# A change to a kernel

A Trainium2 kernel in Tile. Each change is traced through the code before it is run; then its result is given, and at the end why.

## The inputs

From the reference program:

~~~python
D_MODEL = 1024
BATCH = 1
SEQ = 512
DEPTH = 2
N_META = 16
N_A = DEPTH // 2
N_B = DEPTH - N_A
N_HEADS = 8
HEAD_DIM = D_MODEL // N_HEADS
D_FF = 2816
CONV_WIDTH = 3
BLOCK = 128
PAD = (-N_META) % BLOCK
LN_EPS = 1e-5
DEEPNORM_ALPHA = (2 * DEPTH) ** 0.25
DEEPNORM_BETA = (8 * DEPTH) ** -0.25
NEG_INF = -1e30
kernel_name = "yoco_shortconv_fox_macaron_deepnorm"
_drawn_inputs = setup_inputs
def setup_inputs(seed: int = 0) -> dict:
    key = jax.random.key(seed)
    ks = jax.random.split(key, 20)
    f32 = jnp.float32
    def nrm(k, shape, scale):
        return jax.random.normal(k, shape, f32) * scale
    d_s = D_MODEL ** -0.5
    f_s = D_FF ** -0.5
    x = nrm(ks[0], (BATCH, SEQ, D_MODEL), 1.0)
    meta = nrm(ks[1], (N_META, D_MODEL), 1.0)
    ffn1_wg = nrm(ks[2], (DEPTH, D_MODEL, D_FF), d_s)
    ffn1_wu = nrm(ks[3], (DEPTH, D_MODEL, D_FF), d_s)
    ffn1_wd = nrm(ks[4], (DEPTH, D_FF, D_MODEL), f_s * DEEPNORM_BETA)
    ffn2_wg = nrm(ks[5], (DEPTH, D_MODEL, D_FF), d_s)
    ffn2_wu = nrm(ks[6], (DEPTH, D_MODEL, D_FF), d_s)
    ffn2_wd = nrm(ks[7], (DEPTH, D_FF, D_MODEL), f_s * DEEPNORM_BETA)
    ln_gain = 1.0 + nrm(ks[8], (DEPTH, 3, D_MODEL), 0.02)
    ln_bias = nrm(ks[9], (DEPTH, 3, D_MODEL), 0.02)
    conv_w_in = nrm(ks[10], (N_A, D_MODEL, 3 * D_MODEL), d_s)
    conv_w = nrm(ks[11], (N_A, CONV_WIDTH, D_MODEL), CONV_WIDTH ** -0.5)
    conv_w_out = nrm(ks[12], (N_A, D_MODEL, D_MODEL), d_s * DEEPNORM_BETA)
    w_k = nrm(ks[13], (D_MODEL, D_MODEL), d_s)
    w_v = nrm(ks[14], (D_MODEL, D_MODEL), d_s * DEEPNORM_BETA)
    w_f = nrm(ks[15], (D_MODEL, N_HEADS), d_s * 0.5)
    kv_w = jnp.concatenate([w_k, w_v, w_f], axis=1)
    f_bias = 3.0 + nrm(ks[16], (N_HEADS,), 0.5)
    attn_w_q = nrm(ks[17], (N_B, D_MODEL, D_MODEL), d_s)
    attn_w_o = nrm(ks[18], (N_B, D_MODEL, D_MODEL), d_s * DEEPNORM_BETA)
    return {"x": x, "meta": meta,
            "ffn1_wg": ffn1_wg, "ffn1_wu": ffn1_wu, "ffn1_wd": ffn1_wd,
            "ffn2_wg": ffn2_wg, "ffn2_wu": ffn2_wu, "ffn2_wd": ffn2_wd,
            "ln_gain": ln_gain, "ln_bias": ln_bias,
            "conv_w_in": conv_w_in, "conv_w": conv_w, "conv_w_out": conv_w_out,
            "kv_w": kv_w, "f_bias": f_bias,
            "attn_w_q": attn_w_q, "attn_w_o": attn_w_o}
def setup_inputs(seed=0):
    import zlib
    import numpy as np
    out = dict(_drawn_inputs(seed))
    spreads = {}
    factors = {'meta': 10.935, 'f_bias': 26.624, 'attn_w_q': 2.986}
    for name, (base, spread) in spreads.items():
        noise = np.random.default_rng([zlib.crc32(name.encode()), seed]).standard_normal(out[name].shape)
        drawn = base * np.exp(spread * noise) if base else spread * noise
        out[name] = __import__('jax').numpy.asarray(drawn.astype(out[name].dtype))
    for name, factor in factors.items():
        out[name] = (out[name] * factor).astype(out[name].dtype)
    return out
~~~

## The kernel

This version passes the check below. Parts that the changes do not touch are left out, as marked.

~~~python
import math
from contextlib import ExitStack
import concourse.bass as bass
import concourse.tile as tile
from concourse import mybir
from concourse.masks import make_identity
from concourse._compat import with_exitstack
F32 = mybir.dt.float32
F32R = mybir.dt.float32r
I32 = mybir.dt.int32
AF = mybir.ActivationFunctionType
ALU = mybir.AluOpType
AX = mybir.AxisListType
PSUM = bass.MemoryType.PSUM
DRAM = bass.MemoryType.DRAM
P = 128
D = 1024
KD = D // P
S = 512
M = 16
T = S + M
FF = 2816
NF = FF // P
H = 8
DEPTH = 2
ALPHA = (2 * DEPTH) ** 0.25
EPS = 1e-5
NEG = -1e30
QSCALE = 1.0 / math.sqrt(P)
CHUNKS = ((0, 4), (4, 6), (10, 6), (16, 6))
LEAD = 3
LAG = (5, 7)
SOON = 600
AHEAD = 3
SPAN = (((0, 264), (264, 264)), ((16, 256), (272, 256), (16, 512)))
HW = 264
KH = KD // 2
@with_exitstack
def trunk_kernel(
    ctx: ExitStack,
    tc: tile.TileContext,
    x, meta,
    ffn1_wg, ffn1_wu, ffn1_wd, ffn2_wg, ffn2_wu, ffn2_wd,
    ln_gain, ln_bias, conv_w_in, conv_w, conv_w_out, kv_w, f_bias,
    attn_w_q, attn_w_o, out,
):
    nc = tc.nc
    cpool = ctx.enter_context(tc.tile_pool(name="cpool", bufs=1))
    act = ctx.enter_context(tc.tile_pool(name="act", bufs=1))
    xp = ctx.enter_context(tc.tile_pool(name="xp", bufs=14))
    hid = ctx.enter_context(tc.tile_pool(name="hid", bufs=12))
    rawp = ctx.enter_context(tc.tile_pool(name="rawp", bufs=3))
    wp = ctx.enter_context(tc.tile_pool(name="wp", bufs=5))
    gup = ctx.enter_context(tc.tile_pool(name="gup", bufs=8))
    nrm = ctx.enter_context(tc.tile_pool(name="nrm", bufs=1))
    tiny = ctx.enter_context(tc.tile_pool(name="tiny", bufs=2))
    dram = ctx.enter_context(tc.tile_pool(name="dram", bufs=1, space=DRAM))
    psp = ctx.enter_context(tc.tile_pool(name="psp", bufs=8, space=PSUM))
    def psum(name):
        return psp.tile([P, 512], F32, tag="ps", name=name)
    def htile(name, dtype=F32R):
        return hid.tile([P, T], dtype, tag="h", name=name)
    def gtile(name, n=T, dtype=F32):
        return gup.tile([P, T + 2], dtype, tag="g", name=name)[:, :n]
    def xtile(name, dtype=F32R):
        return xp.tile([P, KH, HW], dtype, tag="x", name=name)
    ident = cpool.tile([P, P], F32, name="ident")
    make_identity(nc, ident)
    ones_pre = cpool.tile([P, P], F32R, name="ones_pre")
    nc.gpsimd.memset(ones_pre.bitcast(F32), 1.0 / P)
    ones_all = cpool.tile([P, P], F32, name="ones_all")
    nc.gpsimd.memset(ones_all, 1.0 / D)
    tri = cpool.tile([P, P], F32, name="tri")
# ... lines 74 to 78 left out
    vecs = cpool.tile([P, 120], F32, name="vecs")
    fbias = cpool.tile([H, 1], F32, name="fbias")
    cqT = cpool.tile([P, 4, H], F32, name="cqT")
    y = act.tile([P, KD, T], F32, name="y")
    k_dram = dram.tile([H, P, T], F32, name="k_dram")
    v_dram = dram.tile([H, P, 5 * P], F32, name="v_dram")
    c_dram = dram.tile([H, T], F32, name="c_dram")
    def cols(t, h, layer):
        o, w = SPAN[layer][h]
        return t[:, :, o:o + w]
    def split_w(src, shape, home=None):
        n = math.prod(shape)
        if home:
            wh, wl = (home(t).rearrange("p k c -> p (k c)")[:, :KD * P] for t in ("wh", "wl"))
        else:
            wh = wp.tile([P, KD * P], F32R, tag="wh", name="wh")
            wl = wp.tile([P, KD * P], F32R, tag="wl", name="wl")
        if len(shape) == 3:
            a, b = (t[:, :n].rearrange("p (j k n) -> p j k n", j=shape[0], k=shape[1]) for t in (wh, wl))
        else:
            a, b = (t[:, :n].rearrange("p (k n) -> p k n", k=shape[0]) for t in (wh, wl))
        nc.scalar.copy(a, src)
        nc.vector.tensor_tensor(b, src, a.bitcast(F32), ALU.subtract)
        return a, b
    class Weights:
        def __init__(self, w_ap, r0, kn, c0, n):
            self.a, self.r0, self.kn, self.c0, self.n = w_ap, r0, kn, c0, n
            self.raw, self.got, self.home = {}, {}, {}
        def load(self, m):
            g = m // 2
            if g not in self.raw:
                raw = rawp.tile([P, KD, 256], F32, tag="raw", name="raw")
                self.raw[g] = raw
                c = self.c0 + g * 256
                nc.sync.dma_start(
                    raw[:, :self.kn, :],
                    self.a[self.r0:self.r0 + self.kn * P, c:c + 256].rearrange("(k p) n -> p k n", p=P))
            return self.raw[g]
        def __call__(self, m):
            if m not in self.got:
                raw = self.load(m)
                g = m - m % 2
                if self.kn <= KH:
                    src = raw[:, :self.kn, :].rearrange("p k (j n) -> p j k n", j=2)
                    wh, wl = split_w(src, (2, self.kn, P))
                    for j in range(2):
                        self.got[g + j] = wh[:, j], wl[:, j]
                else:
                    self.got[m] = split_w(
                        raw[:, :self.kn, (m - g) * P:(m - g + 1) * P], (self.kn, P), self.home.get(m))
            return self.got[m]
    class Quads:
        def __init__(self, aps):
            self.aps, self.raws, self.got, self.home = aps, {}, {}, {}
        def load(self, half):
            if half not in self.raws:
                raw = rawp.tile([P, KD, 256], F32, tag="raw", name="raw")
                raw = raw.rearrange("p (j k) n -> p j k n", j=2)
                self.raws[half] = raw
                for j, a in enumerate(self.aps):
                    nc.sync.dma_start(
                        raw[:, j], a[half * KH * P:(half + 1) * KH * P, :].rearrange(
                            "(k p) n -> p k n", p=P))
            return self.raws[half]
        def part(self, m, half):
            return self.load(half)[:, :, :, m * P:(m + 1) * P]
        def sums(self):
            if "s" in self.got:
                return
            s = wp.tile([P, KD * P], F32, tag="ws", bufs=1, name="s")
            s = s.rearrange("p (j k n) -> p j k n", j=2, k=KH)
            self.got["s"] = s
            a11, a21, a22 = self.part(0, 0), self.part(1, 0), self.part(1, 1)
            nc.vector.tensor_tensor(s, a21, a22, ALU.add)
            nc.vector.tensor_tensor(a21, a11, a21, ALU.add)
            nc.vector.tensor_tensor(a11, a11, s, ALU.add)
        def __call__(self, name):
            if name not in self.got:
                if name[0] == "s":
                    self.sums()
                if name == "s4":
                    a12 = self.part(0, 1)
                    nc.vector.tensor_tensor(a12, a12, self.part(0, 0), ALU.add)
                src = {"a11": lambda: self.part(0, 0), "a12": lambda: self.part(0, 1),
                       "a21": lambda: self.part(1, 0), "a22": lambda: self.part(1, 1), "s1": lambda: self.got["s"],
                       "s2": lambda: self.part(0, 0), "s3": lambda: self.part(1, 0),
                       "s4": lambda: self.part(0, 1)}[name]()
                self.got[name] = split_w(src, (2, KH, P), self.home.get(name))
            return self.got[name]
    waiting = []
    def later(n, fn):
        waiting.append([n, fn])
    def tick():
        for entry in waiting:
# ... lines 173 to 177 left out
    def flush():
        while waiting:
            tick()
    def gemms(jobs, ks, start=True, stop=True, chained=False):
        for k in ks:
            for ps, (wh, wl), (rh, rl) in jobs:
                for j, (a, b) in enumerate(((wl, rh), (wh, rl), (wh, rh))):
                    nc.tensor.matmul(
                        ps, lhsT=a[:, k, :], rhs=b(k),
                        start=start and k == ks[0] and j == 0,
                        stop=stop and k == ks[-1] and j == 2, skip_group_check=chained)
                tick()
    def run(units):
        gemms([job for jobs, _ in units for job in jobs], range(KD))
        for _, finish in units:
            finish()
    def split_x(dst_h, dst_l, src32):
        nc.scalar.copy(dst_h, src32)
        nc.vector.tensor_tensor(dst_l, src32, dst_h.bitcast(F32), ALU.subtract)
    class Plain:
        def __init__(self, layer):
            self.layer = layer
            self.q = {}
        def made(self, h, m):
            w = SPAN[self.layer][h][1]
            yv = cols(y, h, self.layer)
            key = (m // KH, h)
            if key not in self.q:
                self.q[key] = xtile("xh"), xtile("xl")
            a, b = self.q[key]
            k = m % KH
            split_x(a[:, k:k + 2, :w], b[:, k:k + 2, :w], yv[:, m:m + 2, :])
        def sums(self):
            pass
        def operands(self, h):
            w = SPAN[self.layer][h][1]
            return tuple(
                (lambda k, i=i: self.q[k // KH, h][i][:, k % KH, :w]) for i in range(2))
    class Mixed:
        def __init__(self, layer):
            self.layer = layer
            self.w = SPAN[layer][0][1]
            self.q = {}
        def tiles(self, name, k):
            if name == "b12":
                for t in ("xh", "xl"):
                    self.q[name, t, k] = htile(t)[:, :2 * self.w].rearrange("p (k c) -> p k c", k=2)
                return tuple(self.q[name, t, k] for t in ("xh", "xl"))
            if name not in self.q:
                self.q[name] = xtile("xh"), xtile("xl")
            return tuple(t[:, k:k + 2, :self.w] for t in self.q[name])
        def part(self, i, j, k):
            return cols(y, j, self.layer)[:, i * KH + k:i * KH + k + 2, :]
        def made(self, h, m):
            i, k = m // KH, m % KH
            split_x(*self.tiles(f"b{i + 1}{h + 1}", k), self.part(i, h, k))
        def sums(self):
            b = self.part
            w = self.w
            new = lambda n: gtile(n, 2 * w).rearrange("p (k c) -> p k c", k=2)
            t = {}
            for k in range(0, KH, 2):
                t1 = new("t1")
                nc.vector.tensor_tensor(t1, b(0, 0, k), b(0, 1, k), ALU.subtract)
                split_x(*self.tiles("t1", k), t1)
            for k in range(0, KH, 2):
                t3, t2 = new("t3"), new("t2")
                nc.vector.tensor_tensor(t3, b(1, 1, k), b(0, 1, k), ALU.subtract)
                nc.vector.scalar_tensor_tensor(t2, b(0, 0, k), -1.0, t3, ALU.mult, ALU.subtract)
                split_x(*self.tiles("t2", k), t2)
                t[k] = t2, t3
            for k in range(0, KH, 2):
                split_x(*self.tiles("t3", k), t[k][1])
            for k in range(0, KH, 2):
                t4, t2 = new("t4"), t[k][0]
                nc.vector.scalar_tensor_tensor(t4, t2, -1.0, b(1, 0, k), ALU.mult, ALU.subtract)
                split_x(*self.tiles("t4", k), t4)
        def __getitem__(self, name):
            if name == "b12":
                return tuple(
                    (lambda k, t=t: self.q["b12", t, k - k % 2][:, k % 2, :]) for t in ("xh", "xl"))
            a, b = self.q[name]
            return (lambda k: a[:, k, :self.w]), (lambda k: b[:, k, :self.w])
# ... lines 261 to 270 left out
    class Norm:
        def __init__(self, layer, i, eps, to):
            self.layer, self.i, self.eps, self.to = layer, i, eps, to
            self.s1, self.s2, self.sq, self.early = {}, {}, {}, {}
        def tmp(self, h, tag, bufs=2):
            w = SPAN[self.layer][h][1]
            return nrm.tile([P, HW], F32, tag=tag, bufs=bufs, name=tag)[:, :w]
        def pre(self, h, scale):
            yv = cols(y, h, self.layer)
            w = yv.shape[2]
            first = nrm.tile([P, HW], F32R, tag="first", bufs=1, name="first")[:, :w]
# ... lines 282 to 298 left out
        def add(self, h, m, gather):
            if h not in self.s2:
                self.early.setdefault(h, []).append((m, gather))
                return
            gather()
            yv = cols(y, h, self.layer)
            if m == 1:
                self.s1[h] = self.tmp(h, "s1")
            sq = self.tmp(h, "sq", 3)
            nc.scalar.activation(sq, yv[:, m, :], AF.Square)
            if m == KD - 1:
                self.sq[h] = sq
                return
            nc.gpsimd.tensor_tensor(
                self.s1[h], yv[:, 0, :] if m == 1 else self.s1[h], yv[:, m, :], ALU.add)
            nc.gpsimd.tensor_tensor(self.s2[h], self.s2[h], sq, ALU.add)
# ... lines 315 to 325 left out
        def finish(self, h, pd, pv):
            yv = cols(y, h, self.layer)
            w = yv.shape[2]
            v = self.tmp(h, "v", 1)
            nc.scalar.activation(v, pd, AF.Square)
            nc.vector.scalar_tensor_tensor(v, pv, self.eps, v, ALU.add, ALU.subtract)
            r, a = self.tmp(h, "r", 1), self.tmp(h, "a", 1)
            rsqrt(v, r, a)
            b = self.tmp(h, "b", 1)
            nc.vector.scalar_tensor_tensor(b, pd, -1.0, r, ALU.mult, ALU.mult)
            rb, bb = (t.unsqueeze(1).broadcast_to([P, 2, w]) for t in (r, b))
            for m in range(0, KD, 2):
                ym = yv[:, m:m + 2, :]
                nc.vector.tensor_tensor(ym, ym, rb, ALU.mult)
                nc.vector.tensor_tensor(ym, ym, bb, ALU.add)
                for j in range(m, m + 2):
                    c = self.i * KD + j
                    nc.scalar.activation(
                        yv[:, j, :], yv[:, j, :], AF.Identity,
                        scale=vecs[:, c:c + 1], bias=vecs[:, 48 + c:49 + c])
                self.to.made(h, m)
    def lagged(n, head, layer, group=1, tail=0):
        seq = [[(m, h) for m in range(g, min(g + group, head))]
               for h in range(2) for g in range(0, head, group)]
        for m in range(head, n):
            seq += [[(m, 0)], [(m, 1)]] if layer == 0 or m >= n - tail else [[(m, 2)]]
        return seq
    def products(seq, w, kn, operands, opened, layer, first=3):
        ks = list(range(kn - 2)) + [kn - 1, kn - 2]
        pss = {}
        def part(m, h, ks, start):
            if start:
                pss[m, h] = psum("pd_")[:, :SPAN[layer][h][1]]
            gemms([(pss[m, h], w(m), operands(h))], ks, start=start, stop=ks[-1] == kn - 2)
        if opened:
            first = 0
        for m, h in seq[:first]:
            part(m, h, ks[:-1], True)
        for n, (m, h) in enumerate(seq):
            if (m, h) in opened:
                pss[m, h] = opened[m, h]
                gemms([(pss[m, h], w(m), operands(h))], [kn - 1], start=False)
            elif n < first:
                part(m, h, ks[-1:], False)
            else:
                part(m, h, ks, True)
            yield (m, h), pss.pop((m, h))
    def down(layer, w, kn, operands, first, norm, scale, opened=None):
        if norm:
            seq = [(m, h) for g in (range(LEAD), range(LEAD, KD)) for h in range(2) for m in g]
        else:
            seq = [mh for g in lagged(KD, 0, layer) for mh in g]
        if opened:
            seq = [(0, 1), (0, 0), (1, 1)] + [mh for mh in seq if mh not in ((0, 1), (0, 0), (1, 1))]
        for (m, h), ps in products(seq, w, kn, operands, opened or {}, layer):
            ym = cols(y, h, layer)[:, m, :]
            if norm and m > 0:
                norm.add(h, m, lambda ym=ym, ps=ps: nc.vector.tensor_tensor(ym, ym, ps, ALU.add))
            elif first:
                nc.vector.scalar_tensor_tensor(ym, ym, scale, ps, ALU.mult, ALU.add)
            else:
                nc.vector.tensor_tensor(ym, ym, ps, ALU.add)
            if norm:
                if m == 0:
                    norm.pre(h, scale if first else None)
                if m == KD - 1:
                    later(LAG[h], lambda h=h: norm.post(h))
    class Unit:
        def __init__(self, quads, xs, outs):
            self.quads, self.xs, self.w = quads, xs, xs.w
            self.outs = outs
            self.t = {}
        def bank(self, name):
            self.t[name] = [psum(f"p{name}{j}")[:, :self.w] for j in range(2)]
        def product(self, bank, left, right, start):
            if start:
                self.bank(bank)
# ... lines 403 to 406 left out
        def out(self, j, m, h):
            if (j, m) not in self.t:
                self.t[j, m] = self.outs[j](m)
            o, w = h * self.w, self.w
            return self.t[j, m][:, o:o + w]
        def p1(self):
            self.product("b", "a11", "b11", True)
            for j in range(2):
                nc.scalar.copy(self.out(j, 0, 0), self.t["b"][j])
        def p2(self):
            self.product("a", "a12", "b21", True)
            for j in range(2):
                o = self.out(j, 0, 0)
                nc.vector.tensor_tensor(o, self.t["a"][j], o, ALU.add)
        def p5(self):
            self.product("c", "s1", "t1", True)
        def p6(self):
            self.product("b", "s2", "t2", False)
            for j in range(2):
                nc.scalar.copy(self.out(j, 0, 1), self.t["b"][j])
        def p7(self):
            self.product("b", "s3", "t3", False)
            for j in range(2):
                o = self.out(j, 1, 1)
                nc.scalar.copy(o, self.t["b"][j])
                nc.vector.scalar_tensor_tensor(
                    o, o, -1.0, self.t["c"][j], ALU.mult, ALU.subtract)
        def p4(self):
            self.product("b", "a22", "t4", False)
        def p3(self):
            self.product("c", "s4", "b22", False)
            for j in range(2):
                o = self.out(j, 0, 1)
                nc.vector.tensor_tensor(o, self.t["c"][j], o, ALU.add)
    class Direct:
        def __init__(self, quads, xs):
            self.quads, self.xs, self.w = quads, xs, xs.w
            quads.home = {"a11": xtile}
        def half(self, h, finish):
            ps = {(j, m): psum(f"pc{j}{m}")[:, :self.w] for m in range(2) for j in range(2)}
            for n in range(2):
                for m in range(2):
                    wh, wl = self.quads(f"a{m + 1}{n + 1}")
                    for j in range(2):
                        gemms([(ps[j, m], (wh[:, j], wl[:, j]), self.xs[f"b{n + 1}{h + 1}"])],
                              range(KH), start=n == 0, stop=n == 1, chained=True)
            for m in range(2):
                finish(m, h, ps[0, m], ps[1, m])
    def run_units(units, finish, direct=None, after=None):
        if direct:
            for h in range(2):
                units[0].half(h, direct)
            if after:
                after(0)
        i0 = int(direct is not None)
        units[i0].p1()
        units[i0].p2()
        for i, u in list(enumerate(units))[i0:]:
            nxt = units[i + 1] if i + 1 < len(units) else None
            u.p5()
            u.p6()
            u.p7()
            if nxt:
                nxt.p1()
            u.p4()
            u.p3()
            finish(i, u)
            if after:
                after(i)
            if nxt:
                nxt.p2()
    def ffn(layer, wg, wu, wd, ln, xs, to, last=None, ready=None, fresh=True):
        norm = Norm(layer, ln, 4 * EPS, to) if not last else None
        o0, w = SPAN[xs.layer][0][0], xs.w
        for c, (f0, fn) in enumerate(CHUNKS):
            hh, hl = {}, {}
            def split_h(j, a, src, hh=hh, hl=hl):
                if j not in hh:
                    hh[j], hl[j] = htile("hh"), htile("hl")
                n = src.shape[1]
                split_x(hh[j][:, o0 + a:o0 + a + n], hl[j][:, o0 + a:o0 + a + n], src)
            def finish(i, u, split_h=split_h):
                g = [u.t[0, m] for m in range(2)]
                v = [u.t[1, m] for m in range(2)]
                nc.scalar.activation(g[1][:, :w], u.t["b"][0], AF.Silu, scale=-1.0)
                nc.scalar.activation(g[1][:, w:2 * w], g[1][:, w:2 * w], AF.Silu)
                nc.vector.scalar_tensor_tensor(
                    g[1][:, :w], u.t["b"][1], -1.0, g[1][:, :w], ALU.mult, ALU.mult)
                nc.vector.tensor_tensor(g[1][:, w:2 * w], g[1][:, w:2 * w], v[1][:, w:2 * w], ALU.mult)
                split_h(2 * i + 1, 0, g[1][:, :2 * w])
                nc.scalar.activation(g[0][:, :2 * w], g[0][:, :2 * w], AF.Silu)
                nc.vector.tensor_tensor(g[0][:, :2 * w], g[0][:, :2 * w], v[0][:, :2 * w], ALU.mult)
                split_h(2 * i, 0, g[0][:, :2 * w])
            def direct(m, h, pg, pu, split_h=split_h):
                sg = gtile("sg", w)
                nc.scalar.activation(sg, pg, AF.Silu)
                nc.vector.tensor_tensor(sg, sg, pu, ALU.mult)
                split_h(m, h * w, sg)
            units = []
            for i in range(fn // 2):
                c0 = (f0 + 2 * i) * P
                q = ready if ready and not (c or i) else Quads([a[:, c0:c0 + 256] for a in (wg, wu)])
                if c or i or not fresh:
                    units.append(Unit(q, xs, [lambda m: gtile("g"), lambda m: gtile("u")]))
                else:
                    units.append(Direct(q, xs))
            run_units(units, finish, direct if fresh and c == 0 else None)
            def operands(h, hh=hh, hl=hl):
                o, w = SPAN[layer][h]
                return (lambda k: hh[k][:, o:o + w]), (lambda k: hl[k][:, o:o + w])
            wts = Weights(wd, f0 * P, fn, 0, KD)
            if last and c == len(CHUNKS) - 1:
                wts.home = {m: xtile for m in range(5, KD)}
                last(wts, fn, operands)
                return
            down(layer, wts, fn, operands, c == 0,
                 norm if c == len(CHUNKS) - 1 else None, 2 * ALPHA)
    ctx.enter_context(tc.manual_schedule(engines={mybir.EngineType.PE}))
    xs0 = Mixed(0)
    first = Quads([a[0][:, :256] for a in (ffn1_wg, ffn1_wu)])
    half = D // 2
    rows = ((0, P), (P, 120), (248, P), (376, P), (504, 8))
    mt = [htile("mt", F32)[:M, :half] for _ in range(2)]
    for j in range(2):
        nc.sync.dma_start(mt[j], meta[:, j * half:(j + 1) * half])
    xt = []
    for i, (r0, n) in enumerate(rows):
        xt.append([htile("xt", F32)[:n, :half] for _ in range(2)])
        for j in range(2):
            nc.sync.dma_start(xt[-1][j], x[0, r0:r0 + n, j * half:(j + 1) * half])
# ... lines 537 to 544 left out
    def turn_x(h):
        c0, w = SPAN[0][h]
        for m in range(KD):
            ps = psum("pt")
            parts = [(mt, M)] if h == 0 else []
            parts += [(xt[i], rows[i][1]) for i in ((0, 1) if h == 0 else (2, 3, 4))]
            o = 0
            for src, n in parts:
                nc.tensor.transpose(
                    out=ps[:, o:o + n], in_=src[m // KH][:, (m % KH) * P:(m % KH + 1) * P],
                    identity=ident[:n, :n])
                o += n
            nc.scalar.copy(y[:, m, c0:c0 + w], ps[:, :w])
            if m % 2:
                xs0.made(h, m - 1)
        if h == 1:
            xs0.sums()
    def turn_vecs():
        ps = psum("pvec")
        nc.tensor.transpose(out=ps[:, :120], in_=vr, identity=ident[:120, :120])
        nc.vector.tensor_copy(vecs, ps[:, :120])
    turn_x(0)
    later(KD, lambda: turn_x(1))
    later(8 * KD, turn_vecs)
    xc = Plain(0)
    ffn(0, ffn1_wg[0], ffn1_wu[0], ffn1_wd[0], 0, xs0, xc, ready=first)
    w_in = [Weights(conv_w_in[0], 0, KD, j * D, KD) for j in range(3)]
    zh, zl = {}, {}
    us = {}
    def ztile(d, i, name):
        if i not in d:
            if i < 6:
                d[i] = htile(name)
            else:
                t = xtile(name).rearrange("p k c -> p (k c)")
                d[6], d[7] = t[:, :T], t[:, T:2 * T]
        return d[i]
    def conv_u(i, h):
        o, w = SPAN[0][h]
        pc, pv = (psum(n)[:, :w] for n in ("pcc", "pcv"))
        def finish():
            if h == 0:
                us[i] = gtile("us", T + 2)
                nc.gpsimd.memset(us[i][:, 0:2], 0.0)
            cs = gtile("cs", w)
            nc.scalar.copy(cs, pc)
            nc.vector.tensor_tensor(us[i][:, 2 + o:2 + o + w], cs, pv, ALU.mult)
        xo = xc.operands(h)
        return [(pc, w_in[1](i), xo), (pv, w_in[2](i), xo)], finish
    def conv_b(i, h):
        o, w = SPAN[0][h]
        pb = psum("pcb")[:, :w]
        def finish():
            u = us[i]
            tap = lambda j: vecs[:, 96 + j * KD + i:96 + j * KD + i + 1]
            z = gtile("z", w)
            nc.scalar.mul(z, u[:, o:o + w], tap(0))
            for j in (1, 2):
                nc.vector.scalar_tensor_tensor(
                    z, u[:, o + j:o + j + w], tap(j), z, ALU.mult, ALU.add)
            nc.vector.tensor_tensor(z, z, pb, ALU.mult)
            split_x(ztile(zh, i, "zh")[:, o:o + w], ztile(zl, i, "zl")[:, o:o + w], z)
        return [(pb, w_in[0](i), xc.operands(h))], finish
    for part, i, h in (
            (conv_u, 0, 0), (conv_u, 1, 0), (conv_b, 0, 0), (conv_u, 0, 1), (conv_b, 0, 1),
            (conv_u, 1, 1), (conv_b, 1, 0), (conv_b, 1, 1)):
        run([part(i, h)])
    for i in range(2, KD):
        for h in range(2):
            run([conv_u(i, h), conv_b(i, h)])
    def z_operands(h):
        o, w = SPAN[0][h]
        return (lambda k: zh[k][:, o:o + w]), (lambda k: zl[k][:, o:o + w])
    xs1 = Mixed(0)
    down(0, Weights(conv_w_out[0], 0, KD, 0, KD), KD, z_operands, True,
         Norm(0, 1, EPS, xs1), ALPHA)
    xs2 = Mixed(0)
    ffn(0, ffn2_wg[0], ffn2_wu[0], ffn2_wd[0], 2, xs1, xs2)
    def turn_v(head, vT):
        vk, vm = gtile("vk", 4 * P), tiny.tile([M, P], F32, tag="vm", name="vm")
        pt = psum("pvt")
        for t in range(4):
            nc.tensor.transpose(
                out=pt[:, t * P:(t + 1) * P], in_=vT[:, t * P:(t + 1) * P], identity=ident)
        nc.vector.tensor_copy(vk, pt)
        pm = psum("pvm")
        nc.tensor.transpose(out=pm[:M, :P], in_=vT[:, 4 * P:T], identity=ident)
        nc.vector.tensor_copy(vm, pm[:M, :P])
        nc.gpsimd.dma_start(
            v_dram[head, :, 0:4 * P].rearrange("p (t d) -> p t d", d=P),
            vk.rearrange("p (t d) -> p t d", d=P))
        nc.gpsimd.dma_start(v_dram[head, 0:M, 4 * P:5 * P], vm)
    def kv_store(i, m, kT, vT):
        head = 2 * i + m
        nc.gpsimd.dma_start(k_dram[head], kT)
        later(KD, lambda: turn_v(head, vT))
    def kv_done(i, u):
        for j in range(2):
            nc.scalar.mul(u.out(j, 1, 0), u.t["b"][j], -1.0)
        for m in range(2):
            kv_store(i, m, u.t[0, m], u.t[1, m])
# ... lines 646 to 648 left out
        for j, ps in enumerate(pss):
# ... lines 650 to 654 left out
    c_keep = nrm.tile([H, T], F32, name="c_keep")
    def gates(i):
        if i != 1:
            return
        fr = tiny.tile([P, KD, H], F32, tag="fr", bufs=1, name="fr")
        nc.gpsimd.dma_start(fr, kv_w[:, 2 * D:2 * D + H].rearrange("(k p) n -> p k n", p=P))
        fh = wp.tile([P, KD * P], F32R, tag="wh", name="fh").rearrange("p (k n) -> p k n", k=KD)
        fl = wp.tile([P, KD * P], F32R, tag="wl", name="fl").rearrange("p (k n) -> p k n", k=KD)
        nc.gpsimd.memset(fh.bitcast(F32), 0.0)
        nc.gpsimd.memset(fl.bitcast(F32), 0.0)
        fn = wp.tile([P, KD * P], F32R, tag="wh", name="fn").rearrange("p (k n) -> p k n", k=KD)
        fm = wp.tile([P, KD * P], F32R, tag="wl", name="fm").rearrange("p (k n) -> p k n", k=KD)
# ... lines 667 to 684 left out
        nc.scalar.activation(e, e, AF.Exp, scale=-1.0)
# ... lines 686 to 688 left out
        nc.vector.tensor_tensor(q2, q, q, ALU.mult)
        nc.vector.tensor_scalar(acc, q2, 1.0 / 17, None, ALU.mult)
        for n in (15, 13, 11, 9, 7, 5, 3):
            nc.vector.scalar_tensor_tensor(acc, acc, 1.0 / n, q2, ALU.add, ALU.mult)
        nc.vector.scalar_tensor_tensor(acc, acc, 1.0, q, ALU.add, ALU.mult)
        nc.vector.tensor_scalar(z, z, 0.0, None, ALU.min)
        nc.vector.scalar_tensor_tensor(z, acc, -2.0, z, ALU.mult, ALU.add)
        nc.vector.memset(e, 1.0)
        nc.vector.tensor_tensor_scan(c_keep, e, z, 0.0, ALU.mult, ALU.add)
        nc.gpsimd.dma_start(c_dram, c_keep)
    kv_units = []
    for i in range(H // 2):
        q = Quads([kv_w[:, j * D + i * 256:j * D + (i + 1) * 256] for j in range(2)])
        kv_units.append(Unit(
            q, xs2, [lambda m: htile("kT", F32), lambda m: htile("vT", F32)])
            if i else Direct(q, xs2))
    run_units(kv_units, kv_done, kv_direct, gates)
    def turn_c():
        for t in range(4):
            pt = psum("pct")
            nc.tensor.transpose(
                out=pt[:, :H], in_=c_keep[:, M + t * P:M + (t + 1) * P], identity=ident[:H, :H])
            nc.vector.tensor_copy(cqT[:, t, :], pt[:, :H])
    later(20 * KD, turn_c)
    xq = Plain(1)
    ffn(1, ffn1_wg[1], ffn1_wu[1], ffn1_wd[1], 3, xs2, xq, fresh=False)
    opened = {}
    o_w = Weights(attn_w_o[0], 0, KD, 0, KD)
    q_w = Weights(attn_w_q[0], 0, KD, 0, H)
    qs, kts, vts, cks, ss, pTs, oh, ol = ({} for _ in range(8))
    def fetch(head):
        kts[head] = gtile("kt")
        nc.sync.dma_start(kts[head], k_dram[head])
        vt, v4 = gtile("vt", 4 * P), tiny.tile([M, P], F32, tag="v4", bufs=4, name="v4")
        vts[head] = vt, v4
        nc.sync.dma_start(
            vt.rearrange("p (t d) -> p t d", d=P),
            v_dram[head, :, 0:4 * P].rearrange("p (t d) -> p t d", d=P))
        nc.sync.dma_start(v4, v_dram[head, 0:M, 4 * P:5 * P])
        cks[head] = gtile("ck")
        nc.sync.dma_start(cks[head], c_dram[head:head + 1, :].broadcast_to([P, T]))
    def project(heads, parts):
        def unit(head, part):
            o, w = SPAN[1][part]
            ps = psum("pq")[:, :w]
            def finish():
                if part == 0:
                    qs[head] = htile("q", F32)
                nc.scalar.mul(qs[head][:, o:o + w], ps, QSCALE)
            return [(ps, q_w(head), xq.operands(part))], finish
        run([unit(head, part) for head in heads for part in parts])
    def scores(head):
# ... lines 741 to 744 left out
        for t in range(4):
# ... lines 746 to 757 left out
            mx = tiny.tile([P, 1], F32, tag="mx", bufs=4, name="mx")
            nc.vector.tensor_reduce(mx, s, AX.X, ALU.max, negate=True)
            sm = tiny.tile([P, 1], F32, tag="sm", bufs=4, name="sm")
# ... lines 761 to 764 left out
    def turn(head):
        pT = [wp.tile([P, KD * P], F32, tag=tag, name="pT").rearrange("p (j q) -> p j q", j=2)
              for tag in ("wh", "wl")]
        for j in range(1, 4):
            nc.gpsimd.memset(pT[j // 2][:, j % 2, j * P - M:j * P], 0.0)
        pE = tiny.tile([M, M], F32, tag="pE", bufs=2, name="pE")
        pm = psum("ppm")
        for t, s in enumerate(ss.pop(head)):
            n = (t + 1) * P
            pt = psum("ppt")
            for j in range(t + 1):
                nc.tensor.transpose(
                    out=pt[:, j * P:(j + 1) * P], in_=s[:, j * P:(j + 1) * P],
                    identity=ident)
            for b in range(0, t + 1, 2):
                c = min(2, t + 1 - b)
                nc.scalar.copy(
                    pT[b // 2][:, 0:c, t * P:n],
                    pt[:, b * P:(b + c) * P].rearrange("p (j q) -> p j q", q=P))
            nc.tensor.transpose(out=pm[:M, t * P:n], in_=s[:, n:n + M], identity=ident)
        for t in range(4):
            q = slice((t + 1) * P - M, (t + 1) * P)
            rest = pE if t == 3 else pT[(t + 1) // 2][:M, (t + 1) % 2, q]
            nc.vector.tensor_copy(rest, pm[:M, q])
        pTs[head] = pT, pE
# ... lines 790 to 797 left out
    def mix(head):
        (pT, pE), (vt, v4) = pTs.pop(head), vts[head]
        po = psum("po")
        for j in range(4):
            q0 = max(0, j * P - M)
            nc.tensor.matmul(
                po[:, q0:S], lhsT=vt[:, j * P:(j + 1) * P], rhs=pT[j // 2][:, j % 2, q0:S],
                start=j == 0, stop=False)
        nc.tensor.matmul(po[:, S - M:S], lhsT=v4, rhs=pE, start=False, stop=True)
        split_x(otile(oh, head, "oh")[:, M:], otile(ol, head, "ol")[:, M:], po)
    def o_operands(h):
        o, w = SPAN[1][h]
        return (lambda k: oh[k][:, o:o + w]), (lambda k: ol[k][:, o:o + w])
    def ahead(ks):
        for m in range(AHEAD):
            if ks[0] == 0:
                opened[m, 0] = psum("po_")[:, :SPAN[1][0][1]]
            gemms([(opened[m, 0], o_w(m), o_operands(0))], ks, start=ks[0] == 0, stop=False)
# ... lines 816 to 840 left out
    step(6)
    ahead([3])
    step(7)
    ahead([4])
    turn(6)
    ahead([5])
    mix(6)
    turn(7)
    ahead([6])
    mix(7)
    xs3 = Mixed(1)
    down(1, o_w, KD, o_operands, True, Norm(1, 4, EPS, xs3), ALPHA, opened)
    def last(w, kn, operands):
        gain, bias = (
            xtile(n, F32).rearrange("p k c -> p (k c)")[:, :D] for n in ("gain", "bias"))
        nc.gpsimd.dma_start(gain, ln_gain[1, 2:3, :].broadcast_to([P, D]))
        nc.gpsimd.dma_start(bias, ln_bias[1, 2:3, :].broadcast_to([P, D]))
        for h in range(2):
            yv = cols(y, h, 1)
            pt = {}
            st = tiny.tile([P, 2, 2, 6], F32, tag="st", name="st")
            def turn(m, yv=yv, pt=pt, st=st):
                g = m // 4
                for t in range(2):
                    if m % 4 == 0:
                        pt[t, g] = psum("pout")
                    nc.tensor.transpose(
                        out=pt[t, g][:, (m % 4) * P:(m % 4 + 1) * P],
                        in_=yv[:, m, t * P:(t + 1) * P], identity=ident)
                    if m % 4 == 3:
                        nc.vector.bn_stats(out=st[:, t, g, :], in_=pt[t, g])
            def finish(h=h, pt=pt, st=st):
                mv = tiny.tile([P, 2, 2], F32, tag="mv", name="mv")
                for t in range(2):
                    nc.vector.bn_aggr(out=mv[:, t, :], in_=st[:, t, :, :])
                v, r, a = (tiny.tile([P, 2], F32, tag=n, name=n) for n in "vra")
                nc.vector.tensor_scalar(v, mv[:, :, 1], 4 * EPS, None, ALU.add)
                rsqrt(v, r, a)
                for t in range(2):
                    for g in range(2):
                        o = gtile("o", 512)
                        c = slice(g * 512, (g + 1) * 512)
                        nc.vector.scalar_tensor_tensor(
                            o, pt[t, g], mv[:, t, 0:1], gain[:, c], ALU.subtract, ALU.mult)
                        nc.vector.scalar_tensor_tensor(
                            o, o, r[:, t:t + 1], bias[:, c], ALU.mult, ALU.add)
                        r0 = (2 * h + t) * P
                        nc.sync.dma_start(out[0, r0:r0 + P, c], o)
            for (m, _), ps in products(
                    [(m, h) for m in range(KD)], w, kn, operands, {}, 1, 0 if h else 3):
                nc.vector.tensor_tensor(yv[:, m, :], yv[:, m, :], ps, ALU.add)
                later(4 + kn * max(0, 3 - m) * h, lambda m=m, turn=turn: turn(m))
            later(KD // 2, finish)
        flush()
    ffn(1, ffn2_wg[1], ffn2_wu[1], ffn2_wd[1], 5, xs3, None, last=last)
_INS = [
    "x", "meta", "ffn1_wg", "ffn1_wu", "ffn1_wd", "ffn2_wg", "ffn2_wu", "ffn2_wd",
    "ln_gain", "ln_bias", "conv_w_in", "conv_w", "conv_w_out", "kv_w", "f_bias",
    "attn_w_q", "attn_w_o",
]
_OUTS = [((1, 512, 1024), "float32")]
def kernel(**inputs):
    import numpy as _np
    import concourse.bacc as _bacc
    import concourse.tile as _tile
    from concourse import mybir as _mybir
    from concourse.bass_utils import run_bass_kernel_spmd as _run
    nc = _bacc.Bacc("TRN2", target_bir_lowering=False, num_devices=1)
    arrays, args = {}, []
    for name in _INS:
        a = _np.ascontiguousarray(inputs[name])
        arrays[f"in_{name}_dram"] = a
        args.append(nc.dram_tensor(f"in_{name}_dram", a.shape, _mybir.dt.from_np(a.dtype), kind="ExternalInput").ap())
    for i, (shape, dtype) in enumerate(_OUTS):
        dt = _mybir.dt.from_np(_np.dtype(dtype))
        args.append(nc.dram_tensor(f"out_{i}_dram", shape, dt, kind="ExternalOutput").ap())
# ... lines 917 to 919 left out
    got = tuple(r.results[0][f"out_{i}_dram"] for i in range(len(_OUTS)))
    return got[0]
~~~

## The check

Each version is built for the chip and then run in the instruction-level simulator with its race detector on. The run must end, and the outputs must be finite and agree with the reference within bounds. A version can fail by a data race, a semaphore race, a deadlock, NaN or inf, wrong values, a read of memory that it has not written, or a refusal by the build. The simulator fills memory that was never written with NaN and refuses most reads of bytes that still belong to an earlier tile. Tile gives a tile its slot at its first write; tiles of one tag take their slots in the order in which the code first writes them, while other ready work may be reordered; a deadlock over slots is found when the kernel is built.

## Change 1, to the kernel above

~~~diff
--- before.py
+++ after.py
@@ -1,5 +1,5 @@
 import math
-from contextlib import ExitStack
+from contextlib import ExitStack, nullcontext
 import concourse.bass as bass
 import concourse.tile as tile
 from concourse import mybir
@@ -29,7 +29,7 @@
 QSCALE = 1.0 / math.sqrt(P)
 CHUNKS = ((0, 4), (4, 6), (10, 6), (16, 6))
 LEAD = 3
-LAG = (5, 7)
+LAG = (4, 5)
 SOON = 600
 AHEAD = 3
 SPAN = (((0, 264), (264, 264)), ((16, 256), (272, 256), (16, 512)))
@@ -86,6 +86,9 @@
     def cols(t, h, layer):
         o, w = SPAN[layer][h]
         return t[:, :, o:o + w]
+    newest = []
+    def behind():
+        return tc.issue_after(newest[-1].ins) if newest else nullcontext()
     def split_w(src, shape, home=None):
         n = math.prod(shape)
         if home:
@@ -98,7 +101,8 @@
         else:
             a, b = (t[:, :n].rearrange("p (k n) -> p k n", k=shape[0]) for t in (wh, wl))
         nc.scalar.copy(a, src)
-        nc.vector.tensor_tensor(b, src, a.bitcast(F32), ALU.subtract)
+        with behind():
+            nc.vector.tensor_tensor(b, src, a.bitcast(F32), ALU.subtract)
         return a, b
     class Weights:
         def __init__(self, w_ap, r0, kn, c0, n):
@@ -128,8 +132,8 @@
                         raw[:, :self.kn, (m - g) * P:(m - g + 1) * P], (self.kn, P), self.home.get(m))
             return self.got[m]
     class Quads:
-        def __init__(self, aps):
-            self.aps, self.raws, self.got, self.home = aps, {}, {}, {}
+        def __init__(self, aps, home=None):
+            self.aps, self.raws, self.got, self.home = aps, {}, {}, home
         def load(self, half):
             if half not in self.raws:
                 raw = rawp.tile([P, KD, 256], F32, tag="raw", name="raw")
@@ -149,21 +153,23 @@
             s = s.rearrange("p (j k n) -> p j k n", j=2, k=KH)
             self.got["s"] = s
             a11, a21, a22 = self.part(0, 0), self.part(1, 0), self.part(1, 1)
-            nc.vector.tensor_tensor(s, a21, a22, ALU.add)
-            nc.vector.tensor_tensor(a21, a11, a21, ALU.add)
-            nc.vector.tensor_tensor(a11, a11, s, ALU.add)
+            with behind():
+                nc.vector.tensor_tensor(s, a21, a22, ALU.add)
+                nc.vector.tensor_tensor(a21, a11, a21, ALU.add)
+                nc.vector.tensor_tensor(a11, a11, s, ALU.add)
         def __call__(self, name):
             if name not in self.got:
                 if name[0] == "s":
                     self.sums()
                 if name == "s4":
                     a12 = self.part(0, 1)
-                    nc.vector.tensor_tensor(a12, a12, self.part(0, 0), ALU.add)
+                    with behind():
+                        nc.vector.tensor_tensor(a12, a12, self.part(0, 0), ALU.add)
                 src = {"a11": lambda: self.part(0, 0), "a12": lambda: self.part(0, 1),
                        "a21": lambda: self.part(1, 0), "a22": lambda: self.part(1, 1), "s1": lambda: self.got["s"],
                        "s2": lambda: self.part(0, 0), "s3": lambda: self.part(1, 0),
                        "s4": lambda: self.part(0, 1)}[name]()
-                self.got[name] = split_w(src, (2, KH, P), self.home.get(name))
+                self.got[name] = split_w(src, (2, KH, P), self.home)
             return self.got[name]
     waiting = []
     def later(n, fn):
@@ -193,7 +199,7 @@
             finish()
     def split_x(dst_h, dst_l, src32):
         nc.scalar.copy(dst_h, src32)
-        nc.vector.tensor_tensor(dst_l, src32, dst_h.bitcast(F32), ALU.subtract)
+        return nc.vector.tensor_tensor(dst_l, src32, dst_h.bitcast(F32), ALU.subtract)
     class Plain:
         def __init__(self, layer):
             self.layer = layer
@@ -206,7 +212,7 @@
                 self.q[key] = xtile("xh"), xtile("xl")
             a, b = self.q[key]
             k = m % KH
-            split_x(a[:, k:k + 2, :w], b[:, k:k + 2, :w], yv[:, m:m + 2, :])
+            return split_x(a[:, k:k + 2, :w], b[:, k:k + 2, :w], yv[:, m:m + 2, :])
         def sums(self):
             pass
         def operands(self, h):
@@ -230,16 +236,19 @@
             return cols(y, j, self.layer)[:, i * KH + k:i * KH + k + 2, :]
         def made(self, h, m):
             i, k = m // KH, m % KH
-            split_x(*self.tiles(f"b{i + 1}{h + 1}", k), self.part(i, h, k))
+            return split_x(*self.tiles(f"b{i + 1}{h + 1}", k), self.part(i, h, k))
         def sums(self):
             b = self.part
             w = self.w
             new = lambda n: gtile(n, 2 * w).rearrange("p (k c) -> p k c", k=2)
             t = {}
+            self.left("a11")
+            self.left("a12")
             for k in range(0, KH, 2):
                 t1 = new("t1")
                 nc.vector.tensor_tensor(t1, b(0, 0, k), b(0, 1, k), ALU.subtract)
                 split_x(*self.tiles("t1", k), t1)
+            self.left("s1")
             for k in range(0, KH, 2):
                 t3, t2 = new("t3"), new("t2")
                 nc.vector.tensor_tensor(t3, b(1, 1, k), b(0, 1, k), ALU.subtract)
@@ -343,7 +352,8 @@
                     nc.scalar.activation(
                         yv[:, j, :], yv[:, j, :], AF.Identity,
                         scale=vecs[:, c:c + 1], bias=vecs[:, 48 + c:49 + c])
-                self.to.made(h, m)
+                last = self.to.made(h, m)
+            newest.append(last)
     def lagged(n, head, layer, group=1, tail=0):
         seq = [[(m, h) for m in range(g, min(g + group, head))]
                for h in range(2) for g in range(0, head, group)]
@@ -370,14 +380,20 @@
             else:
                 part(m, h, ks, True)
             yield (m, h), pss.pop((m, h))
-    def down(layer, w, kn, operands, first, norm, scale, opened=None):
+    def down(layer, w, kn, operands, first, norm, scale, opened=None, ahead=None):
         if norm:
             seq = [(m, h) for g in (range(LEAD), range(LEAD, KD)) for h in range(2) for m in g]
         else:
             seq = [mh for g in lagged(KD, 0, layer) for mh in g]
         if opened:
             seq = [(0, 1), (0, 0), (1, 1)] + [mh for mh in seq if mh not in ((0, 1), (0, 0), (1, 1))]
-        for (m, h), ps in products(seq, w, kn, operands, opened or {}, layer):
+        for m in range(KD):
+            w.load(m)
+        for n, ((m, h), ps) in enumerate(products(seq, w, kn, operands, opened or {}, layer)):
+            if ahead and n == 2 * LEAD:
+                for m_ in range(KD):
+                    w(m_)
+                ahead()
             ym = cols(y, h, layer)[:, m, :]
             if norm and m > 0:
                 norm.add(h, m, lambda ym=ym, ps=ps: nc.vector.tensor_tensor(ym, ym, ps, ALU.add))
@@ -441,7 +457,6 @@
     class Direct:
         def __init__(self, quads, xs):
             self.quads, self.xs, self.w = quads, xs, xs.w
-            quads.home = {"a11": xtile}
         def half(self, h, finish):
             ps = {(j, m): psum(f"pc{j}{m}")[:, :self.w] for m in range(2) for j in range(2)}
             for n in range(2):
@@ -452,8 +467,11 @@
                               range(KH), start=n == 0, stop=n == 1, chained=True)
             for m in range(2):
                 finish(m, h, ps[0, m], ps[1, m])
+    def first_four(quads):
+        return lambda: [quads(n) for n in ("a11", "a21", "a12", "a22")]
     def run_units(units, finish, direct=None, after=None):
         if direct:
+            units[0].xs.left = units[1].quads
             for h in range(2):
                 units[0].half(h, direct)
             if after:
@@ -475,7 +493,7 @@
                 after(i)
             if nxt:
                 nxt.p2()
-    def ffn(layer, wg, wu, wd, ln, xs, to, last=None, ready=None, fresh=True):
+    def ffn(layer, wg, wu, wd, ln, xs, to, last=None, ready=None, ahead=None):
         norm = Norm(layer, ln, 4 * EPS, to) if not last else None
         o0, w = SPAN[xs.layer][0][0], xs.w
         for c, (f0, fn) in enumerate(CHUNKS):
@@ -505,12 +523,13 @@
             units = []
             for i in range(fn // 2):
                 c0 = (f0 + 2 * i) * P
-                q = ready if ready and not (c or i) else Quads([a[:, c0:c0 + 256] for a in (wg, wu)])
-                if c or i or not fresh:
+                fresh = ready and not (c or i)
+                q = ready if fresh else Quads([a[:, c0:c0 + 256] for a in (wg, wu)])
+                if not fresh:
                     units.append(Unit(q, xs, [lambda m: gtile("g"), lambda m: gtile("u")]))
                 else:
                     units.append(Direct(q, xs))
-            run_units(units, finish, direct if fresh and c == 0 else None)
+            run_units(units, finish, direct if ready and c == 0 else None)
             def operands(h, hh=hh, hl=hl):
                 o, w = SPAN[layer][h]
                 return (lambda k: hh[k][:, o:o + w]), (lambda k: hl[k][:, o:o + w])
@@ -520,10 +539,11 @@
                 last(wts, fn, operands)
                 return
             down(layer, wts, fn, operands, c == 0,
-                 norm if c == len(CHUNKS) - 1 else None, 2 * ALPHA)
+                 norm if c == len(CHUNKS) - 1 else None, 2 * ALPHA, None,
+                 ahead if c == len(CHUNKS) - 1 else None)
     ctx.enter_context(tc.manual_schedule(engines={mybir.EngineType.PE}))
     xs0 = Mixed(0)
-    first = Quads([a[0][:, :256] for a in (ffn1_wg, ffn1_wu)])
+    first = Quads([a[0][:, :256] for a in (ffn1_wg, ffn1_wu)], xtile)
     half = D // 2
     rows = ((0, P), (P, 120), (248, P), (376, P), (504, 8))
     mt = [htile("mt", F32)[:M, :half] for _ in range(2)]
@@ -567,8 +587,11 @@
     later(KD, lambda: turn_x(1))
     later(8 * KD, turn_vecs)
     xc = Plain(0)
-    ffn(0, ffn1_wg[0], ffn1_wu[0], ffn1_wd[0], 0, xs0, xc, ready=first)
     w_in = [Weights(conv_w_in[0], 0, KD, j * D, KD) for j in range(3)]
+    for j in (1, 2):
+        w_in[j].home = {0: xtile}
+    ffn(0, ffn1_wg[0], ffn1_wu[0], ffn1_wd[0], 0, xs0, xc, ready=first,
+        ahead=lambda: (w_in[1](0), w_in[2](0)))
     zh, zl = {}, {}
     us = {}
     def ztile(d, i, name):
@@ -611,15 +634,20 @@
         run([part(i, h)])
     for i in range(2, KD):
         for h in range(2):
-            run([conv_u(i, h), conv_b(i, h)])
+            run([conv_u(i, h)])
+            run([conv_b(i, h)])
     def z_operands(h):
         o, w = SPAN[0][h]
         return (lambda k: zh[k][:, o:o + w]), (lambda k: zl[k][:, o:o + w])
     xs1 = Mixed(0)
+    f2 = Quads([a[0][:, :256] for a in (ffn2_wg, ffn2_wu)], xtile)
     down(0, Weights(conv_w_out[0], 0, KD, 0, KD), KD, z_operands, True,
-         Norm(0, 1, EPS, xs1), ALPHA)
+         Norm(0, 1, EPS, xs1), ALPHA, ahead=first_four(f2))
     xs2 = Mixed(0)
-    ffn(0, ffn2_wg[0], ffn2_wu[0], ffn2_wd[0], 2, xs1, xs2)
+    kv_quads = [
+        Quads([kv_w[:, j * D + i * 256:j * D + (i + 1) * 256] for j in range(2)], None if i else xtile)
+        for i in range(H // 2)]
+    ffn(0, ffn2_wg[0], ffn2_wu[0], ffn2_wd[0], 2, xs1, xs2, ready=f2, ahead=first_four(kv_quads[0]))
     def turn_v(head, vT):
         vk, vm = gtile("vk", 4 * P), tiny.tile([M, P], F32, tag="vm", name="vm")
         pt = psum("pvt")
@@ -697,8 +725,7 @@
         nc.vector.tensor_tensor_scan(c_keep, e, z, 0.0, ALU.mult, ALU.add)
         nc.gpsimd.dma_start(c_dram, c_keep)
     kv_units = []
-    for i in range(H // 2):
-        q = Quads([kv_w[:, j * D + i * 256:j * D + (i + 1) * 256] for j in range(2)])
+    for i, q in enumerate(kv_quads):
         kv_units.append(Unit(
             q, xs2, [lambda m: htile("kT", F32), lambda m: htile("vT", F32)])
             if i else Direct(q, xs2))
@@ -711,10 +738,11 @@
             nc.vector.tensor_copy(cqT[:, t, :], pt[:, :H])
     later(20 * KD, turn_c)
     xq = Plain(1)
-    ffn(1, ffn1_wg[1], ffn1_wu[1], ffn1_wd[1], 3, xs2, xq, fresh=False)
+    q_w = Weights(attn_w_q[0], 0, KD, 0, H)
+    q_w.home = {m: xtile for m in range(2)}
+    ffn(1, ffn1_wg[1], ffn1_wu[1], ffn1_wd[1], 3, xs2, xq, ahead=lambda: (q_w(0), q_w(1)))
     opened = {}
     o_w = Weights(attn_w_o[0], 0, KD, 0, KD)
-    q_w = Weights(attn_w_q[0], 0, KD, 0, H)
     qs, kts, vts, cks, ss, pTs, oh, ol = ({} for _ in range(8))
     def fetch(head):
         kts[head] = gtile("kt")
@@ -849,7 +877,8 @@
     ahead([6])
     mix(7)
     xs3 = Mixed(1)
-    down(1, o_w, KD, o_operands, True, Norm(1, 4, EPS, xs3), ALPHA, opened)
+    f4 = Quads([a[1][:, :256] for a in (ffn2_wg, ffn2_wu)], xtile)
+    down(1, o_w, KD, o_operands, True, Norm(1, 4, EPS, xs3), ALPHA, opened, first_four(f4))
     def last(w, kn, operands):
         gain, bias = (
             xtile(n, F32).rearrange("p k c -> p (k c)")[:, :D] for n in ("gain", "bias"))
@@ -892,7 +921,7 @@
                 later(4 + kn * max(0, 3 - m) * h, lambda m=m, turn=turn: turn(m))
             later(KD // 2, finish)
         flush()
-    ffn(1, ffn2_wg[1], ffn2_wu[1], ffn2_wd[1], 5, xs3, None, last=last)
+    ffn(1, ffn2_wg[1], ffn2_wu[1], ffn2_wd[1], 5, xs3, None, last=last, ready=f4)
 _INS = [
     "x", "meta", "ffn1_wg", "ffn1_wu", "ffn1_wd", "ffn2_wg", "ffn2_wu", "ffn2_wd",
     "ln_gain", "ln_bias", "conv_w_in", "conv_w", "conv_w_out", "kv_w", "f_bias",
~~~

### Trace

**1. The hunks in order.**
- Import of `nullcontext`; `LAG` (5, 7) becomes (4, 5).
- `newest` and `behind()`: an `issue_after` edge to the newest norm's last VectorE subtract, put on `split_w` and on the adds in `Quads`.
- `Quads.home` becomes one function for every name, in place of a dict with `a11` only; tag `x` of `xp`, 14 slots.
- `split_x` and `made` return their subtract.
- `Mixed.sums` calls `self.left` for `a11`, `a12`, `s1`; tags `raw`, `wh`, `wl`, `ws`.
- `Norm.finish` appends to `newest`.
- `down` loads all four raws first; at `n == 6` it splits all eight weights and calls `ahead()`.
- `Direct` no longer sets `home`; `first_four` is new; `run_units` sets `xs.left`.
- `ffn` replaces `fresh` by `ready` and passes `ahead` on chunk 3.
- `first`, `f2`, `kv_quads[0]`, `f4` get `xtile` as home; `w_in[1]`, `w_in[2]`, `q_w` get it for their first columns.
- `conv_u` and `conv_b` run separately.

Parts of `tick`, `post`, `pre`, `product`, `otile`, `kv_direct` and lines 537 to 544 are left out; the diff does not touch them.

**2. Is `left` set before `sums` reads it?** `xs0.sums()` runs inside `turn_x(1)`, queued by `later(KD, ...)`. The first tick comes in `units[0].half(0, direct)`, after `units[0].xs.left = units[1].quads`. For `xs1`, `xs2`, `xs3`, `post(1)` is queued after the last product of `down`, and the next tick lies in a `run_units` with a `Direct` unit. The attribute exists each time.

**3. Does a split weight fit an `x` tile?** `xtile` holds 4 × 264 = 1056 elements per partition; `[:, :KD * P]` takes 1024. The dtype is F32R, as for `wh`. ScalarE writes `a` and VectorE writes `b` before any matmul reads them.

**4. Lifetimes in tag `x` for a `Mixed`.** `b11`, `b21`, `b22` take 2 tiles each (`b12` goes to `htile`): 6. `t1` to `t4` take 8. The total is 14, equal to `bufs=14`, and every `Unit` up to chunk 3 reads them. A `Direct` weight in tag `x` must therefore be written before the last `t` tiles and be released for them.

**5. The passing version, first `ffn`.** Writes in code order: `b11`, `b21` (4), `a11` (6), `b22` (8), `t1`, `t2`, `t3` (14), `t4`. `t4` waits for the `a11` pair. `a21`, `a12`, `a22` sit in `wh`/`wl`, so `half(0)` ends, `half(1)` reads `a11` for the last time, and `t4` gets its slots. The count agrees with the constant.

**6. The changed version, first `ffn`.** `Quads([...], xtile)` and `split_w(src, (2, KH, P), self.home)` put all four names in tag `x`. The diff applies `first_four` to `f2`, `kv_quads[0]` and `f4`, and not to `first`. In the printed lines the splits of `first` are made on demand in `half`.
- `turn_x(0)`: `b11`, `b21`, tiles 1 to 4.
- `half(0)`, n=0, m=0: `a11`, tiles 5 and 6. Two `gemms` calls of 4 k each give ticks 1 to 8.
- Tick 8: `turn_x(1)` writes `b22` (7, 8), then `xs0.sums()` writes `t1` (9, 10), `t2` (11, 12), `t3` (13, 14), `t4` (15, 16).
- n=0, m=1: `a21`, tiles 17 and 18; then `a12` (19, 20) and `a22` (21, 22).

Can tile 15 get a slot? The twelve `b` and `t` tiles live until chunk 3. Only `a11` could leave, and its last readers are in `half(1)`. TensorE is under `manual_schedule`, so those matmuls stand behind the `a21` matmuls of `half(0)`. `a21` is first written after `t4` in the same tag, so it waits for `t4`. The chain `t4` → release of `a11` → `half(1)` → `half(0)` with `a21` → `t4` closes on itself.

**7. Does the exact tick matter?** If `tick` fires at 9, `a21` is written earlier: 4 + 2 + 2 + 2 = 10 tiles, `t1` and `t2` reach 14, and `t3` waits. `a12` is asked for after tick 16, behind `t4`, and `half(0)` needs it before any weight is released. The same cycle forms. Even with `a11` gone, 14 long-lived tiles leave nothing for the later weights.

**8. The other `x` counts.**
- Convolution: `w_in` homes 4, `xc` 8, `ztile` 2: at most 14.
- `f2`: `zh`/`zl` 2, weights 8, `b11`/`b21` 4 make 14. `b22` follows the last product of `down`, which frees the z pair. The `t` tiles wait for `half(1)`, whose weights are already written.
- `kv_quads[0]`: `xs1` is finished at chunk 3's `down`; 8 + 6 = 14, then the `t` tiles replace the weights.
- `q_w`: 4 + `xq` 8 = 12.
- `f4`: as `f2`, apart from whatever `otile` takes.

For `f2`, `kv_quads[0]` and `f4` the early split is what keeps the order sound.

**9. `wh`/`wl` at `n == 6`.** With `LEAD = 3` the sequence is (0,0), (1,0), (2,0), (0,1), (1,1), (2,1), (3,0). With `opened` it is (0,1), (0,0), (1,1), (1,0), (2,0), (2,1), (3,0). In both, weights 0 to 2 have had their last matmul by n=6, and weights 3 to 7 fill the 5 slots exactly.

**10. `raw`, 3 slots.** `w.load` asks for groups 0 to 3. Group 3 waits for group 0, which the splits of weights 0 and 1 release. The `ahead` loads come after all eight splits. `w_in[1]` and `w_in[2]` hold two raws until `conv_u(1, 0)`, and `w_in[0]` takes the third. No cycle here.

**11. Early `left` splits.** The order `a11`, `a12`, `s1` is that of `p1`, `p2`, `p5`. `a11` is split before `nc.vector.tensor_tensor(a11, a11, s, ALU.add)` overwrites the raw, and `a12` before the `s4` add. The values are unchanged; the three pairs fit in `wh`/`wl` once `down` is done.

**12. `behind()`.** `newest` is empty during the first `ffn` until its norm, so `nullcontext()` applies and step 6 is unaffected. Afterwards each edge points to an earlier VectorE instruction. The splits that `down` still needs are traced at n=6, before `finish(0)`, which is queued at n=10. They cannot fall behind it.

**13. `LAG` and the split `run`.** `post(h)` is queued after `norm.add(h, 7, ...)` and only runs sooner, well before the operands of half 1 are looked up. Separate `run` calls hold fewer PSUM banks at once.

**14. Weighing.** One fault follows from the printed lines on every schedule: `first` places `a21`, `a12`, `a22` in tag `x` behind `t1` to `t4`, which with the `b` tiles fill all 14 slots. It lies in the first `ffn`. The one doubt is whether lines 537 to 544 already split all four weights; the printed lines show no such call. The forecast is a deadlock over slots, found at build.

Verdict before the run: it deadlocks (chance of passing: 10 in 100).

### Result

The version deadlocked.

~~~text
DeadlockException: Deadlock detected!
Tile raw_290 (needed by I-291, InstDMACopy from kernel.py::143) is waiting for a slot of tag 'raw' (without tag= or offset=, a tile's tag is its name) of pool 'rawp' (bufs=3); all of that tag's slots are held by raw_122, raw_137, raw_283.
Tile xh_337 (needed by I-339, InstTensorCopy from kernel.py::201) is waiting for a slot of tag 'x' of pool 'xp' (bufs=14); all of that tag's slots are held by wh_201, wl_202, xh_155, xh_181, xh_267, xh_299, xh_319, xh_329, xl_156, xl_182, xl_268, xl_300, xl_320, xl_330.
If the tiles on a line above must be live at the same time, raise bufs= for their tag or give some of them another tag.
  line 946, in kernel: with _tile.TileContext(nc) as tc:
~~~

## Trying a fix

Step 6 found it: `xh_337` is `t4`; `wh_201`/`wl_202` are `a11`. The other line joins that cycle: `raw_290`, for `left("a12")`, needs `raw_122` or `raw_137`, kept for the late splits of `first`. A repair must split all four before `sums`; wh/wl would leave `raw` stuck.

~~~diff
--- before.py
+++ after.py
@@ -585,4 +585,5 @@
         nc.vector.tensor_copy(vecs, ps[:, :120])
     turn_x(0)
+    first_four(first)()
     later(KD, lambda: turn_x(1))
     later(8 * KD, turn_vecs)
~~~

Tag `x` now takes 4 tiles for `b11`, `b21`, 8 weights and 2 for `b22`: 14. `t1` to `t4` wait only for `half(1)`, whose operands are all written before them. Both raws of `first` are free for `left`. The new risk is tag `g`: the `t` staging tiles and `vr` fill its 8 slots, so `sg` waits for `half(1)`; 4 + 4 PSUM banks let that run. Left-out `otile` and `kv_direct` remain a doubt. Chance of passing: 84 in 100.

The patched version passed the check.

The patched version passed in the simulator; it was not run on a chip. The pass confirms that splitting all four weights of `first` before `sums` clears both waits, and that the `otile` and `kv_direct` doubts, a guess at left-out lines, hid no fault. This cures the fault for the check and keeps every line of the change. It gives up only the on-demand splits of `first`. The "must" in the try is too strict. By the printed lines, if `first` kept only `a11` in tag `x` and `xs0.sums()` made no `left` calls, the first `ffn` would write its tiles up to the `down` of chunk 3 in the order of the passing version; that was not run, and it would take back more of the change.

## Why change 1 failed

The rule comes from the check: tiles of one tag are first written in code order. A tile that waits for a slot therefore holds back those written after it in that tag, even when the slot's release needs one of them.

The kernel before the change had the same `t4` wait. There `quads.home = {"a11": xtile}` left the other weights in `wh`/`wl`.

On a chip. The build stops while the instructions are being ordered, so no program exists and nothing reaches a chip.

The trace in hindsight. Step 6 decided it; the tag and the pool size match its count. Step 10 is incomplete: it left out the `raw` loads caused by `self.left` in the first `ffn`, so the second line of the message went unpredicted. That wait hangs off the cycle of step 6 rather than joining it, as the try put it: `raw_290` waits for splits that stand behind `t4`, but neither `t4` nor the splits of `first` need `raw_290`. The result settles two doubts. A single `wh`/`wl` pair among the holders shows that the left-out lines did not split all four weights, and that `turn_x(1)` ran before `a21`, so step 7's alternative did not occur. Steps 2, 6, 8 and 13 rested on left-out parts of `tick`, `post` or `otile`.

To carry over. When a change moves short-lived tiles into a tag that long-lived tiles will fill, list the tag's first writes in code order at every call site, deferred callbacks included. Check that the tile waiting for a slot does not stand ahead of a tile that the release needs.
